# A change to a kernel

A Trainium2 kernel in raw Bass. Each change is traced through the code before it is run; then its result is given, and at the end why.

## The inputs

From the reference program:

~~~python
D_MODEL = 1024
BATCH = 1
SEQ = 512
DEPTH = 2
GRID_W = 64
CTX_LEN = 256
HEAD_DIM = 64
NA_HEADS = 4
NA_WIN_R = 8
NA_WIN_C = 16
ML_HEADS = 4
ML_CONV = 3
ML_CHUNK = 128
MLA_HEADS = 8
MLA_NOPE = 64
MLA_ROPE = 32
MLA_V = 64
Q_LORA = 384
KV_LORA = 256
NA_W = NA_HEADS * HEAD_DIM
ML_W = ML_HEADS * HEAD_DIM
MLA_W = MLA_HEADS * MLA_V
D_MIX = NA_W + ML_W + MLA_W
D_FF = -(-8 * D_MODEL // (3 * 256)) * 256
ROPE_BASE = 10000.0
EPS = 1e-6
Q_BLOCK = 128
NA_SCALE = HEAD_DIM ** -0.5
MLA_SCALE = (MLA_NOPE + MLA_ROPE) ** -0.5
IN_SPLITS = (NA_W, NA_W, NA_W, ML_W, ML_W, ML_W, ML_W, 4 * ML_HEADS, Q_LORA, KV_LORA, MLA_ROPE)
IN_OFFSETS = tuple(sum(IN_SPLITS[:i + 1]) for i in range(len(IN_SPLITS) - 1))
D_IN = sum(IN_SPLITS)
kernel_name = 'hybrid_na_mlstm_mla_dit_block'
_drawn_inputs = setup_inputs
def setup_inputs(seed: int = 0) -> dict:
    key = jax.random.key(seed)
    ks = jax.random.split(key, 24)
    D = D_MODEL
    def nrm(k, shape, s):
        return jax.random.normal(k, shape, jnp.float32) * s
    lin = jnp.linspace(3.0, 6.0, ML_HEADS, dtype=jnp.float32)
    zer = jnp.zeros((ML_HEADS,), jnp.float32)
    gate_base = jnp.concatenate([zer, lin, zer, lin])[None, :]
    return {
        'x': nrm(ks[0], (BATCH, SEQ, D), 1.0),
        'c': nrm(ks[1], (BATCH, D), 1.0),
        'ctx': nrm(ks[2], (BATCH, CTX_LEN, D), 1.0),
        'c_ctx': nrm(ks[3], (D,), 1.0),
        'w_mod': nrm(ks[4], (DEPTH, D, 6 * D), 0.5 * D ** -0.5),
        'b_mod': nrm(ks[5], (DEPTH, 6 * D), 0.02),
        'g_mix': 1.0 + nrm(ks[6], (DEPTH, D), 0.05),
        'g_ffn': 1.0 + nrm(ks[7], (DEPTH, D), 0.05),
        'w_in': nrm(ks[8], (DEPTH, D, D_IN), D ** -0.5),
        'b_gate': gate_base + nrm(ks[9], (DEPTH, 4 * ML_HEADS), 0.1),
        'na_qk_gain': 1.0 + nrm(ks[10], (DEPTH, 2, HEAD_DIM), 0.05),
        'na_rpb': nrm(ks[11], (DEPTH, NA_HEADS, 2 * NA_WIN_R - 1, 2 * NA_WIN_C - 1), 0.2),
        'ml_conv_w': nrm(ks[12], (DEPTH, ML_CONV, 2 * ML_W), ML_CONV ** -0.5),
        'ml_conv_b': nrm(ks[13], (DEPTH, 2 * ML_W), 0.02),
        'ml_head_gain': 1.0 + nrm(ks[14], (DEPTH, ML_HEADS, HEAD_DIM), 0.05),
        'mla_gq': 1.0 + nrm(ks[15], (DEPTH, Q_LORA), 0.05),
        'mla_gkv': 1.0 + nrm(ks[16], (DEPTH, KV_LORA), 0.05),
        'w_uq': nrm(ks[17], (DEPTH, Q_LORA, MLA_HEADS * (MLA_NOPE + MLA_ROPE)), Q_LORA ** -0.5),
        'w_ukv': nrm(ks[18], (DEPTH, KV_LORA, MLA_HEADS * (MLA_NOPE + MLA_V)), KV_LORA ** -0.5),
        'mla_qk_gain': 1.0 + nrm(ks[19], (DEPTH, 2, MLA_NOPE + MLA_ROPE), 0.05),
        'w_out': nrm(ks[20], (DEPTH, D_MIX, D), D_MIX ** -0.5),
        'w_ffn_in': nrm(ks[21], (DEPTH, D, 2 * D_FF), D ** -0.5),
        'w_ffn_out': nrm(ks[22], (DEPTH, D_FF, D), D_FF ** -0.5),
    }
def setup_inputs(seed=0):
    import zlib
    import numpy as np
    out = dict(_drawn_inputs(seed))
    spreads = {}
    factors = {'g_mix': 6.633,
     'na_qk_gain': 8.0,
     'na_rpb': 8.0,
     'ml_conv_b': 36.826,
     'ml_head_gain': 8.0,
     'mla_gq': 8.0,
     'mla_gkv': 8.0,
     'mla_qk_gain': 8.0}
    for name, (base, spread) in spreads.items():
        noise = np.random.default_rng([zlib.crc32(name.encode()), seed]).standard_normal(out[name].shape)
        drawn = base * np.exp(spread * noise) if base else spread * noise
        out[name] = __import__('jax').numpy.asarray(drawn.astype(out[name].dtype))
    for name, factor in factors.items():
        out[name] = (out[name] * factor).astype(out[name].dtype)
    return out
~~~

## The kernel

This version passes the check below. Parts that the changes do not touch are left out, as marked.

~~~python
import concourse.bass as bass
from concourse import mybir
from contextlib import ExitStack
import numpy as np
D_MODEL, SEQ, CTX_LEN, DEPTH = 1024, 512, 256, 2
TOK = CTX_LEN + SEQ
GRID_W, HEAD_DIM = 64, 64
NA_HEADS, NA_WIN_R, NA_WIN_C = 4, 8, 16
ML_HEADS, ML_CHUNK = 4, 128
MLA_HEADS, NOPE, ROPE, V_DIM = 8, 64, 32, 64
QK_DIM = NOPE + ROPE
Q_LORA, KV_LORA = 384, 256
# ... lines 13 to 15 left out
P = 128
KT = D_MODEL // P
# ... lines 18 to 30 left out
UW = 1024
NA_V, NA_QK, NA_OUT = 0, 2, 6
ML_G, ML_QK, ML_O, ML_V, ML_QK1 = 8, 9, 11, 13, 15
MA_CKV, MA_CQ, MA_KR, MA_V, MA_OUT = 17, 19, 22, 25, 30
ML_OUT, MA_HEAD = (23, 26), (24, 27, 28, 29)
# ... lines 36 to 53 left out
RING = 3
RING_AT = 20832
SCOPES = RING_AT + RING * UW + 512
C_GMIX, C_GFFN, C_BMOD = 0, 8, 16
C_NAQ, C_NAK = 64, 66
C_GI, C_GF, C_GM = 67, 68, 69
# ... lines 60 to 67 stand in the diff
    fp32, fp32r, bf16 = mybir.dt.float32, mybir.dt.float32r, mybir.dt.bfloat16
    ALU, ACT, AX = mybir.AluOpType, mybir.ActivationFunctionType, mybir.AxisListType
    es = ExitStack()
    with es:
        def sb(name, shape, dt=fp32, stack=es):
            return stack.enter_context(nc.sbuf_tensor(name, shape, dt))
        def sem(name):
            return es.enter_context(nc.semaphore(name))
        hhi = sb("hhi", [P, KT, TOK], fp32r)
        hlo = sb("hlo", [P, KT, TOK], fp32r)
        whi = sb("whi", [P, 2, UW], fp32r)
        wlo = sb("wlo", [P, 2, UW], fp32r)
        psum = es.enter_context(nc.psum_tensor("psum", [P, 8 * 512], fp32))
        def bank(n):
            return psum[:, 512 * n:512 * n + 512]
# ... lines 83 to 143 left out
        def ma_scope(a):
            d = dict(cqhi=a("cqhi", [P, 3, TOK], fp32r), cqlo=a("cqlo", [P, 3, TOK], fp32r),
                     ckhi=a("ckhi", [P, 2, TOK], fp32r), cklo=a("cklo", [P, 2, TOK], fp32r),
                     sqk=a("masqk", [P, TOK]), sqq=a("masqq", [P, TOK]), kr=a("krraw", [P, TOK]),
# ... lines 148 to 156 left out
        RNG, NRM, NA, ML, MA, FF = (scope(f) for f in (ring_scope, norm_scope, na_scope, ml_scope, ma_scope, ff_scope))
# ... lines 158 to 168 left out
        lc = sb("lc", [P, DEPTH, NCOL])
# ... lines 170 to 182 left out
        xin = [sem(f"xin{k}") for k in range(KT)]
        cin_in, const_in, csil_zero = sem("cond_in"), sem("const_in"), sem("csil_zero")
        cols_in = sem("cols_in")
        rope_in, dirm_read = sem("rope_in"), sem("dirm_read")
        mod0_in = [sem(f"mod0_in{i}") for i in range(MOD_HEAD // 2)]
        ring_in = [sem(f"ring_in{i}") for i in range(RING)]
        small_in, mask_in = sem("small_in"), sem("mask_in")
        raw_full = [sem(f"raw_full{i}") for i in range(RAW)]
        hi_done, lo_done = sem("hi_done"), sem("lo_done")
        w_used = sem("w_used")
        pe_phase, act_phase, dve_phase = sem("pe_phase"), sem("act_phase"), sem("dve_phase")
        act_chain, dve_chain = sem("act_chain"), sem("dve_chain")
        mod_c, mod_row, mod_tr, mod_add = (sem(x) for x in ("mod_halves", "mod_rows", "mod_turned", "mod_added"))
        mod_sums, mod_red = sem("mod_sums"), sem("mod_reduced")
        sq_done, sq_used, st_done = sem("sq_done"), sem("sq_used"), sem("st_done")
        r_done, t_done, h_hi, h_lo = sem("r_done"), sem("t_done"), sem("h_hi"), sem("h_lo")
        s_ps, s_nmx, s_exp, s_rs, s_sc = (sem(x) for x in ("scores", "negmax", "exps", "inv_rowsum", "probs_scaled"))
        t_ps, pt_hi, pt_lo = sem("probsT"), sem("probsT_hi"), sem("probsT_lo")
        pv_ps, o_lo = sem("pv"), sem("o_lo")
        x_free = sem("x_free")
        ff_free = sem("ff_free")
        ff_sa, ff_uf, ff_uhi = sem("ff_silu"), sem("ff_prod"), sem("ff_uhi")
        ev_ps, ev_a = sem("ev_ps"), sem("ev_a")
        out_done = sem("out_done")
        sq2, rs2 = sem("head_squares"), sem("head_rsqrt")
        na_scaled = sem("na_scaled")
        nak_x, nav_x, nav_t, nav_lo = (sem(x) for x in ("na_keys_x", "na_values_out", "na_values_turned", "na_values_lo"))
        bias_ps, bias_ev, o_ps = sem("bias_ps"), sem("bias_ev"), sem("o_ps")
        ml_t, ml_a, ml_d = sem("ml_tensor"), sem("ml_scalar"), sem("ml_vector")
        bank_full = [sem(f"bank_full{i}") for i in range(4)]
# ... lines 213 to 219 stand in the diff
        HG = D_FF // P
        def FFU(j):
            at = 0
            for g, n in enumerate(FF_GROUPS):
                if j < at + n:
# ... lines 225 to 230 left out
        def u0(l, off):
            return l * UNITS + off
# ... lines 233 to 372 left out
        K_PS = psum[:, 512 * 4 + 256:512 * 6]
# ... lines 374 to 389 left out
        def _(sp):
# ... lines 391 to 395 left out
            sp.dma_start(lc[:, :, :], cols).then_inc(cols_in, 16)
# ... lines 397 to 412 left out
            for n in range(0, MOD_HEAD, 2):
# ... lines 414 to 416 left out
                for half in range(2):
                    sp.dma_start(NRM["wm0"][:, HEAD_SLOT[c], 4 * half:4 * half + 4, :],
                                 w_mod[0, c, :, 4 * half:4 * half + 4, :]).then_inc(mod0_in[c], 16)
# ... lines 420 to 450 left out
        def _(pool):
            def lo(u, q, first=False):
# ... lines 453 to 455 left out
                for c in range(0, UW, UW // 4):
                    nc.gpsimd.tensor_tensor(wlo[:, q % 2, c:c + UW // 4], raw[:, q % RAW, c:c + UW // 4],
                                            whi[:, q % 2, c:c + UW // 4], ALU.subtract).then_inc(lo_done, 1)
# ... lines 459 to 464 left out
        def _(act):
            A = nc.scalar.activation
            chain, hi_next, nph, smalls = [0], [0], [0], [0]
            def seq(ins):
                chain[0] += 1
                ins.then_inc(act_chain, 1)
                act.wait_ge(act_chain, chain[0])
            def hi(u, q, first=False):
# ... lines 473 to 476 left out
                A(whi[:, q % 2, :], raw[:, q % RAW, :], ACT.Copy).then_inc(hi_done, 1)
# ... lines 478 to 629 left out
            def ml_act(l, full):
# ... lines 631 to 660 left out
                def v_of(i):
                    act.wait_ge(ml_t, T_(l, f"v{i}"))
                    A(va[:, 2 * i:2 * i + 2, :, 0:64],
                      bank((6, 7, 4)[i]).rearrange("p (t h d) -> p t h d", t=2, h=4), ACT.Copy).then_inc(ml_a, 1)
                def keys_of(pr, name, banks):
                    act.wait_ge(ml_t, T_(l, name))
# ... lines 667 to 676 left out
                act.wait_ge(ml_t, T_(l, "tm"))
# ... lines 678 to 685 left out
                act.wait_ge(ml_t, T_(l, "dec"))
                A(ML["dec"][:, :, :], bank(0)[:, 0:24].rearrange("p (x c) -> p x c", x=4), ACT.Copy).then_inc(ml_a, 1)
                def weights(i):
                    h, cs = ml_unit(l, i)
                    for d in range(2):
                        act.wait_ge(ml_t, T_(l, f"e{'ab'[d]}{i}"))
                        if d == 0 and i >= 2:
                            act.wait_ge(ml_t, T_(l, f"i{i - 2}"))
# ... lines 694 to 714 left out
                for i in range(MLU):
# ... lines 716 to 736 left out
                    if i == 7:
                        act.wait_ge(ml_a, A_(l, "raw_q0"))
                        A(MA["kr"][:, q0:], ML["raw"][:, 2, q0:], ACT.Square).then_inc(ml_a, 1)
# ... lines 740 to 744 left out
                act.wait_ge(ml_t, T_(l, "nk"))
# ... lines 746 to 749 left out
                act.wait_ge(ml_t, T_(l, "nq2"))
# ... lines 751 to 761 left out
            def latent_act(l, full):
# ... lines 763 to 765 left out
                rk, rq = MA["r"][:, 0, :], MA["r"][:, 1, :]
# ... lines 767 to 781 left out
                def v_hi(t):
# ... lines 783 to 785 left out
                    A(v_heads(hhi, t, 1), v[:, :, 1, :], ACT.Copy).then_inc(ma_v, 1)
                def k_square(h):
                    act.wait_ge(k_proj, G(h) + 1)
                    A(MA["sqk"][0:64, :], K_PS[0:64, :], ACT.Square).then_inc(k_sq, 1)
# ... lines 790 to 792 left out
                def k_rsqrt(h):
                    if G(h):
                        act.wait_ge(k_lo, G(h))
                    for x, (c0, c1) in enumerate(((CTX_LEN, TOK), (0, CTX_LEN))):
                        src, b = filled("sumk", h, x)
                        A(rk[:, c0:c1], src[:, 0:c1 - c0], ACT.Ln, bias=eps[:, 0:1], scale=1.0 / QK_DIM).then_inc(bank_free[b], 1)
                    act.wait_ge(bank_free[b], RINGS[l, "sumk", h, 1] // 4 + 1)
                    A(rk, rk, ACT.Exp, scale=-0.5).then_inc(k_r, 1)
                def q_rsqrt(h):
                    if G(h):
                        act.wait_ge(q_lo, G(h))
                    for x, cs in enumerate((XQ, CQ) if full else (XQ,)):
                        src, b = filled("sumq", h, x)
                        A(rq[:, cs], src[:, 0:cs.stop - cs.start], ACT.Ln, bias=eps[:, 0:1],
                          scale=1.0 / QK_DIM).then_inc(bank_free[b], 1)
                    act.wait_ge(bank_free[b], RINGS[l, "sumq", h, 1 if full else 0] // 4 + 1)
                    A(rq[:, 0:qw], rq[:, 0:qw], ACT.Exp, scale=-0.5).then_inc(q_r, 1)
                def k_round(h):
                    act.wait_ge(k_t, G(h) + 1)
                    A(MA["khi"][0:96, h % 2, :], rk[0:96, :], ACT.Copy).then_inc(k_hi, 1)
# ... lines 813 to 831 left out
                def o_round(h, x):
                    cs, ts = (XQ, CQ)[x], (slice(CTX_LEN, TOK), slice(0, CTX_LEN))[x]
                    act.wait_ge(o_mul, o_count(l, h, x) + 1)
                    A(hhi[:, h // 2, ts], MA["of"][:, cs], ACT.Copy).then_inc(o_hi, 1)
# ... lines 836 to 947 left out
        def _(pe):
            mm = nc.tensor.matmul
# ... lines 950 to 959 left out
            def unit(u):
                pe.wait_ge(lo_done, 4 * (u + 1))
                return whi[:, u % 2, :], wlo[:, u % 2, :]
            def tiles_of(x):
                return lambda k: x[:, k, :]
            def feature_unit(u, pair, rr, srch=None, srcl=None, m=P, nk=KT, at=0, done=True, tiles=None, last=None):
                srch, srcl = (tiles_of(hhi), tiles_of(hlo)) if srch is None else (srch, srcl)
                wh, wl = whi[:, u % 2, :], wlo[:, u % 2, :]
# ... lines 968 to 1085 left out
            def na_inputs(l, full):
                ua, ub = u0(l, NA_V), u0(l, NA_V) + 1
                for k in range(KT):
# ... lines 1089 to 1093 left out
                    if k % 4 == 0:
                        wh, wl = unit((ua, ub)[k // 4])
                    pe.wait_ge(h_lo, 16 * l + k + 1)
                    c = 256 * (k % 4)
                    for f in range(2):
                        a = slice(c + P * f, c + P * f + P)
                        mm3(bank(f), wh[:, a], wl[:, a], hhi[:, k, CTX_LEN:], hlo[:, k, CTX_LEN:], k == 0, k == KT - 1)
                        ins = mm3(bank(2 + f)[:, 0:CTX_LEN], wh[:, a], wl[:, a], hhi[:, k, 0:CTX_LEN], hlo[:, k, 0:CTX_LEN],
# ... lines 1102 to 1115 left out
                for g in range(16):
# ... lines 1117 to 1132 left out
                    if k == 0:
                        wh, wl = unit(u + j)
                    for r0, r1 in ranges(full or j):
                        ins = mm3(psum_pair(psum, 2 + j)[:, r0:r1], wh[:, P * k:P * k + P], wl[:, P * k:P * k + P],
                                  hhi[:, k, r0:r1], hlo[:, k, r0:r1], k == 0, k == KT - 1)
# ... lines 1138 to 1143 left out
            def na_second(l, full):
                u = u0(l, NA_QK) + 2
                unit(u)
# ... lines 1147 to 1152 left out
                unit(u + 1)
# ... lines 1154 to 1165 left out
            def att_pe(l):
                steps = PLAN[l, 0] + PLAN[l, 1]
                def scores(s, b, kind, t, a, pr):
# ... lines 1169 to 1173 left out
                    for r0, r1, at in rr:
                        for n, (q, k) in enumerate((("qhi", "khi"), ("qhi", "klo"), ("qlo", "khi"))):
                            for x in range(2):
                                half = slice(64 * x, 64 * x + 64)
                                ins = mm(score_bank(s + x)[:, r0:r1], queries(NA[q][half, pr, :], kind, t),
                                         NA[k][half, pr, r0 + at:r1 + at], start=n == 0, stop=n == 2)
# ... lines 1180 to 1187 left out
                def values(part, s, b, kind, t, a, pr):
                    tiles = (0, 1) if kind == "c" else (0, 1) + NA_VX[t]
                    half = len(tiles) // 2
# ... lines 1191 to 1194 left out
                    for k in (range(half), range(half, 2 * half))[part]:
# ... lines 1196 to 1210 left out
            def ml_pe(l, full):
# ... lines 1212 to 1220 left out
                        nmod[0] += 1
                for i, pair in enumerate((0, 1, 3, 0, 1)):
                    u = u0(l, ML_G) + i
                    unit(u)
                    if i >= 3:
# ... lines 1226 to 1242 stand in the diff
                                                  qk[pr][:, 1, P * c:P * c + P], ident)
                    ins.then_inc(ml_t, 1)
                def turn_out(pr, part, dst):
                    for n, c in enumerate(range(CT, TT) if part == "x" else range(CT)):
                        ins = nc.tensor.transpose(dst[:, P * n:P * n + P], ML["kt"][:, c, P * pr:P * pr + P], ident)
                    ins.then_inc(ml_t, 1)
                def exponents(i):
# ... lines 1250 to 1252 left out
                    for d in range(2):
# ... lines 1254 to 1256 left out
                        mm(dst, selr[:, x:x + P], ML["chi"][:, r0:r0 + w], start=True, stop=False)
                        mm(dst, selr[:, x:x + P], ML["clo"][:, r0:r0 + w], start=False, stop=False)
                        mm(dst, identb[:, :], dirmask[:, d, :].unsqueeze(1).broadcast_to([P, len(cs), P]),
                           start=False, stop=True).then_inc(ml_t, 1)
                def products(i):
# ... lines 1262 to 1265 left out
                    for n, c in enumerate(cs):
                        s = slice(P * c, P * c + P)
                        ins = mm(bank(0)[:, P * n:P * n + P], x[lo:lo + 64, 1, s], x[lo:lo + 64, 0, s], start=True, stop=True)
                    ins.then_inc(ml_t, 1)
                def intra(i):
# ... lines 1271 to 1273 left out
                    for d in range(2):
                        for n, c in enumerate(cs):
                            o = 65 * (len(cs) * d + n)
                            ins = mm(bank(4)[:, o:o + 65], e[:, i % 2, d, P * n:P * n + P], va[:, c, h, :], start=True, stop=True)
                    ins.then_inc(ml_t, 1)
                def inter(i):
# ... lines 1280 to 1284 left out
                    for d in range(2):
                        for n, c in enumerate(cs):
                            o, at = 65 * (len(cs) * d + n), CHUNKS[d].index(c)
                            st = ML["st"][lo:lo + 64, pr, at - 1, d, :] if at else ML["zero"][lo:lo + 64, :]
                            ins = mm(bank(1)[:, o:o + 65], qk[pr][lo:lo + 64, 0, P * c:P * c + P], st, start=True, stop=True)
                    ins.then_inc(ml_t, 1)
                def updates(pr, banks):
                    pe.wait_ge(ml_d, D_(l, f"kw{pr}"))
                    for d in range(2):
                        for n in range(TT - 1):
                            c = CHUNKS[d][n]
                            for a in range(2):
                                ins = mm(banks[d][64 * a:64 * a + 64, 65 * n:65 * n + 65], ML["kw"][:, d, c, 64 * a:64 * a + 64],
                                         va[:, c, 2 * pr + a, :], start=True, stop=True)
                    ins.then_inc(ml_t, 1)
                def latent_piece(j, r):
                    u = u0(l, MA_CKV) + j
                    whole = full or j < 2
                    if r[0]:
                        unit(u)
                        pe.wait_ge(ml_a, A_(l, ("raw_k0", "raw_k1", "raw_q0")[j - 1])) if j else pe.wait_ge(ml_d, D_(l, "s1"))
# ... lines 1306 to 1312 stand in the diff
                mods_one()
                pe.wait_ge(ml_a, A_(l, "ck0"))
                pe.wait_ge(ml_a, A_(l, "o1"))
                turn_keys(0, (bank(2), bank(3)))
                pe.wait_ge(ml_d, D_(l, "rows"))
                for c in range(TT):
# ... lines 1319 to 1321 left out
                ins.then_inc(ml_t, 1)
# ... lines 1323 to 1326 left out
                for x in range(4):
                    ins = mm(bank(0)[:, 6 * x:6 * x + 6], ML["sel2"][:, P * x:P * x + P], ML["small"][:, 3, :], start=True, stop=True)
                ins.then_inc(ml_t, 1)
# ... lines 1330 to 1334 left out
                for i in range(MLU):
# ... lines 1336 to 1338 left out
                    if i == 0:
                        unit(u)
# ... lines 1341 to 1354 left out
                    if i == 1:
                        unit(u + 1)
# ... lines 1357 to 1376 left out
                def sums(src, pair, rr, first, last):
                    for r0, r1 in rr:
                        ins = mm(psum_pair(psum, pair)[:, r0:r1], ones, MA[src][:, r0:r1], start=first, stop=last)
                    return ins
                unit(u0(l, MA_CQ) + 2)
# ... lines 1382 to 1384 left out
                sums("sqq", 3, ranges(True), False, True).then_inc(ml_t, 1)
# ... lines 1386 to 1391 left out
                for j in range(3):
                    pe.wait_ge(ml_a, A_(l, f"sqq{j}"))
                    sums(("kr", "sqk", "sqq")[j], 1, ranges(full), j == 0, j == 2).then_inc(ml_t, 1)
                unit(u0(l, MA_KR))
                pe.wait_ge(ml_a, A_(l, "root_k"))
                feature_unit(u0(l, MA_KR), 3, ranges(True))
            def latent_pe(l, full):
# ... lines 1399 to 1412 left out
                def out_tile(m):
                    u = u0(l, ML_OUT[m // 4])
                    wh, wl = unit(u)
                    if m == 0:
                        pe.wait_ge(ml_d, D_(l, "o1c" if full else "o1x"))
                    for x, (r0, r1) in enumerate(ranges(full)):
                        dst, b = fill("out", m, x)
                        for k in range(2):
                            c = 2 * P * (m % 4) + P * k
                            ins = mm3(dst[:, 0:r1 - r0], wh[:, c:c + P], wl[:, c:c + P], ML["o"][:, k, 0, r0:r1],
# ... lines 1423 to 1446 left out
                def values(h, i):
                    s = lat_step(l, h, i)
                    pe.wait_ge(p_lo, s + 1)
                    if i < TT:
                        if i == 0 and o_count(l, h, 0):
                            pe.wait_ge(o_mul, o_count(l, h, 0) - (1 if full and h else 0))
                        mm3(bank(AV_BANK), v_ones(hhi, h, i), v_ones(hlo, h, i), MA["phi"][:, s % 3, :],
                            MA["plo"][:, s % 3, :], i == 0, i == TT - 1).then_inc(av_x, 1)
                    else:
                        dst, b = fill("avc", h)
                        for k in range(CT):
                            cs = slice(CTX_LEN * k, CTX_LEN * k + CTX_LEN)
                            ins = mm3(dst[:, 0:CTX_LEN], v_ones(hhi, h, k), v_ones(hlo, h, k), MA["phi"][:, s % 3, cs],
                                      MA["plo"][:, s % 3, cs], k == 0, k == CT - 1)
                        ins.then_inc(bank_full[b], 1)
                def v_tile(t):
                    wh, wl = unit(u0(l, MA_V))
                    dst, b = fill("v", t)
                    for k in range(2):
                        ts, c = slice(P * t, P * t + P), slice(512 * k, 512 * k + 512)
                        mm(dst, MA["ckhi"][:, k, ts], wh[:, c], start=k == 0, stop=False)
                        mm(dst, MA["cklo"][:, k, ts], wh[:, c], start=False, stop=False)
                        ins = mm(dst, MA["ckhi"][:, k, ts], wl[:, c], start=False, stop=k == 1)
                    ins.then_inc(bank_full[b], 1)
                def k_project(h):
                    wh, wl = unit(u0(l, MA_HEAD[h // 2]))
                    if h == 0:
                        pe.wait_ge(ml_d, D_(l, "latents"))
                    if G(h):
                        pe.wait_ge(k_t, G(h))
                    for r0, r1 in ranges(True):
                        if r0 == 0 and G(h):
                            pe.wait_ge(q_read, G(h))
                        for k in range(2):
                            c = 512 * (h % 2) + 384 + 64 * k
                            ins = mm3(K_PS[0:64, r0:r1], wh[:, c:c + 64], wl[:, c:c + 64],
                                      MA["ckhi"][:, k, r0:r1], MA["cklo"][:, k, r0:r1], k == 0, k == 1)
                    ins.then_inc(k_proj, 1)
                def q_project(h):
                    wh, wl = unit(u0(l, MA_HEAD[h // 2]))
                    if G(h):
                        pe.wait_ge(q_read, G(h))
                    for r0, r1 in ranges(full):
# ... lines 1490 to 1495 stand in the diff
                                      MA["cqhi"][:, k, r0:r1], MA["cqlo"][:, k, r0:r1], k == 0, k == 2)
                    ins.then_inc(q_proj, 1)
                    if h % 2:
                        pe.drain().then_inc(w_used, 1)
                def k_sums(h):
                    pe.wait_ge(k_sq, G(h) + 1)
                    for x, (r0, r1) in enumerate(ranges(True)):
                        dst, b = fill("sumk", h, x)
                        mm(dst[:, 0:r1 - r0], ones[0:96, :], MA["sqk"][0:96, r0:r1], start=True, stop=True).then_inc(bank_full[b], 1)
                def q_sums(h):
                    pe.wait_ge(q_sq, G(h) + 1)
                    for x, cs in enumerate((XQ, CQ) if full else (XQ,)):
                        dst, b = fill("sumq", h, x)
                        mm(dst[:, 0:cs.stop - cs.start], ones[0:96, :], MA["sqq"][0:96, cs], start=True, stop=True)\
                            .then_inc(bank_full[b], 1)
                def max_scores(h, t):
                    dst, b = fill("max", h, t)
                    mm(dst, MA["qhi"][0:96, h % 2, P * t:P * t + P], MA["khi"][0:96, h % 2, CTX_LEN:TOK],
                       start=True, stop=True).then_inc(bank_full[b], 1)
                def max_context(h, pair):
# ... lines 1516 to 1519 left out
                    for x in range(2):
                        t = 2 * pair + x
                        ins = mm(dst[:, CTX_LEN * x:CTX_LEN * x + CTX_LEN], MA["qhi"][0:96, h % 2, P * t:P * t + P],
                                 MA["khi"][0:96, h % 2, 0:CTX_LEN], start=True, stop=True)
                    ins.then_inc(bank_full[b], 1)
                def max_row(h, x):
                    dst, b = fill("row", h, x)
                    pe.wait_ge(col_max, (2 * G(h) if full else MLA_HEADS * (DEPTH - 1) + G(h)) + x + 1)
                    for t in range(2 if x else 4):
                        c = 12 + t if x else 8 + t
                        ins = mm(dst[96:97, P * t:P * t + P], MA["mx"][:, c:c + 1], ident, start=True, stop=True)
# ... lines 1531 to 1597 left out
            def ff_in_unit(u, par, ab, full, quarters=False):
                wh, wl = (whi[:, u % 2, :], wlo[:, u % 2, :]) if quarters else unit(u)
# ... lines 1600 to 1605 left out
                for i, (r0, r1) in enumerate(rr):
                    for k in range(KT):
# ... lines 1608 to 1610 left out
                        ins = mm3(dst[:, r0 - q0:r1 - q0], wh[:, c:c + P], wl[:, c:c + P],
                                  hhi[:, k, r0:r1], hlo[:, k, r0:r1], k == 0, k == KT - 1)
                ins.then_inc(w_used, 1)
            def ff_first(l, full):
# ... lines 1615 to 1620 left out
                w = (unit(u), unit(u + 1))
# ... lines 1622 to 1676 left out
        def _(dve):
            V = nc.vector
            chain, nph, taken = [0], [0], [0]
            def seq(ins):
                chain[0] += 1
                ins.then_inc(dve_chain, 1)
                dve.wait_ge(dve_chain, chain[0])
# ... lines 1684 to 1783 left out
            def na_query(l, pr, full):
# ... lines 1785 to 1787 left out
                V.scalar_tensor_tensor(t[:, q0:], psum_pair(psum, 2)[:, q0:], lc[:, l, C_NAQ:C_NAQ + 1],
                                       NA["r"][:, q0:], ALU.mult, ALU.mult).then_inc(na_scaled, 1)
# ... lines 1790 to 1893 left out
            def ml_dve(l, full):
# ... lines 1895 to 1911 left out
                V.tensor_scalar(rows[:, 1, :], psum_pair(psum, 0)[64:100, :], lc[0:36, l, C_GM:C_GM + 1],
                                lc[0:36, l, C_GF:C_GF + 1], ALU.mult, ALU.add).then_inc(ml_d, 1)
                def conv(pr, a, u, pair):
# ... lines 1915 to 1921 left out
                    seq(V.drain())
# ... lines 1923 to 1965 left out
                def states(pr, banks):
                    dve.wait_ge(ml_t, T_(l, f"u{pr}"))
                    for n in range(TT - 1):
                        for d in range(2):
                            u, c = banks[d][:, 65 * n:65 * n + 65], CHUNKS[d][n]
                            x = 2 * d + pr
                            if n:
                                ins = V.scalar_tensor_tensor(st[:, pr, n, d, :], st[:, pr, n - 1, d, :],
                                                             ML["dec"][:, x, c:c + 1], u, ALU.mult, ALU.add)
                            else:
                                ins = V.tensor_copy(st[:, pr, 0, d, :], u)
                        if n < TT - 2:
                            seq(ins)
                    ins.then_inc(ml_d, 1)
                def weigh(i):
# ... lines 1981 to 1983 left out
                    dve.wait_ge(ml_t, T_(l, f"p{i}"))
                    V.scalar_tensor_tensor(e[:, i % 2, :, 0:w], bank(0)[:, 0:w].unsqueeze(1).broadcast_to([P, 2, w]),
                                           HEAD_DIM ** -0.5, e[:, i % 2, :, 0:w], ALU.mult, ALU.mult).then_inc(ml_d, 1)
                def join(i):
# ... lines 1988 to 1990 left out
                    dve.wait_ge(ml_t, T_(l, f"x{i}"))
                    for d in range(2):
                        ins = V.tensor_tensor(hs[:, d, :, :], bank(1)[:, 65 * n * d:65 * n * d + 65 * n].rearrange("p (c n) -> p c n", c=n),
                                              tm[:, k0:k0 + n, 1, 32 * d + h:32 * d + h + 1].broadcast_to([P, n, 65]), ALU.mult)
# ... lines 1995 to 1998 left out
                def normalize(h):
                    dve.wait_ge(ml_d, D_(l, f"ad{2 * h + 1}"))
                    x, dn = hin[:, h % 2, :, c0:, :], den[:, :, c0:]
                    seq(V.scalar_tensor_tensor(dn, x[:, :, :, 64], -1.0, x[:, :, :, 64], ALU.mult, ALU.max))
                    for d in range(2):
                        ins = V.tensor_tensor(dn[:, d, :], dn[:, d, :], tm[:, c0:, 2, 32 * d + h], ALU.max)
                    seq(ins)
                    seq(V.reciprocal(dn, dn))
                    seq(V.tensor_tensor(x[:, :, :, 0:64], x[:, :, :, 0:64],
                                        dn.unsqueeze(3).broadcast_to([P, 2, TT - c0, 64]), ALU.mult))
# ... lines 2009 to 2014 left out
                def scale_head(h):
                    dve.wait_ge(ml_a, A_(l, f"rs{h}"))
                    V.tensor_tensor(kt[:, c0:, 64 * h:64 * h + 64], ML["hsum"][:, h % 2, c0:, :],
                                    ML["ssq"][:, c0:].unsqueeze(2).broadcast_to([P, TT - c0, 64]), ALU.mult).then_inc(ml_d, 1)
                def gate(pr, part, src):
                    dve.wait_ge(ml_t, T_(l, f"ht{pr}{part}"))
                    cs = slice(CTX_LEN, TOK) if part == "x" else slice(0, CTX_LEN)
                    of, o = ML["of"][:, cs], ML["o"]
                    seq(V.scalar_tensor_tensor(of, src[:, 0:cs.stop - cs.start], lc[:, l, C_HG + pr:C_HG + pr + 1],
                                               ML["osig"][:, pr, cs], ALU.mult, ALU.mult))
# ... lines 2025 to 2057 left out
                def scaled(j):
# ... lines 2059 to 2061 left out
                    V.scalar_tensor_tensor(src[:, p0:], src[:, p0:], lc[:, l, col:col + 1], MA["r"][:, n, p0:],
                                           ALU.mult, ALU.mult).then_inc(ml_d, 1)
# ... lines 2064 to 2072 left out
            def rotate(x):
                V.tensor_tensor(MA["rt"][64:96, :], x[96:128, :], tab[96:128, :], ALU.mult)
                seq(V.tensor_tensor(x[64:96, :], x[64:96, :], tab[64:96, :], ALU.mult))
                return V.tensor_tensor(x[64:96, :], x[64:96, :], MA["rt"][64:96, :], ALU.add)
            def latent_dve(l, full):
# ... lines 2078 to 2080 left out
                rk, rq, mx = MA["r"][:, 0, :], MA["r"][:, 1, :], MA["mx"]
# ... lines 2082 to 2085 left out
                def probs_lo(h, i):
# ... lines 2087 to 2092 left out
                    if not rounds_twice(i):
                        seq(V.tensor_copy(MA["phi"][:, s % 3, :], MA["p"][:, s % 2, :]))
                    V.tensor_tensor(MA["plo"][:, s % 3, :], MA["p"][:, s % 2, :], MA["phi"][:, s % 3, :],
                                    ALU.subtract).then_inc(p_lo, 1)
                def v_lo(t):
                    at = RINGS[l, "v", t]
                    dve.wait_ge(ma_v, TT * l + t + 1)
                    v = bank(RING_BANKS[at % 4]).rearrange("p (j a n) -> p j a n", j=MLA_HEADS // 2, a=2)
                    V.tensor_tensor(v_heads(hlo, t, 0), v[:, :, 0, :], v_heads(hhi, t, 0), ALU.subtract)
# ... lines 2102 to 2109 stand in the diff
                                           ALU.mult, ALU.mult).then_inc(q_read, 1)
                    dve.wait_ge(q_read, G(h) + 1)
                    rotate(rq[:, XQ]).then_inc(q_t, 1)
                def k_rest(h):
                    dve.wait_ge(k_hi, G(h) + 1)
                    V.tensor_tensor(MA["klo"][0:96, h % 2, :], rk[0:96, :], MA["khi"][0:96, h % 2, :], ALU.subtract).then_inc(k_lo, 1)
# ... lines 2116 to 2131 left out
                def o_scale(h, x):
# ... lines 2133 to 2138 left out
                    if x == 0:
                        V.tensor_tensor(MA["of"][ro, cs], bank(AV_BANK)[ro, :], MA["rec"][ro, cs], ALU.mult).then_inc(o_mul, 1)
                    else:
                        at = RINGS[l, "avc", h]
                        seq(V.tensor_tensor(MA["of"][ro, cs], bank(RING_BANKS[at % 4])[ro, 0:CTX_LEN], MA["rec"][ro, cs], ALU.mult))
                        V.drain().then_inc(bank_free[at % 4], 1)
                        V.drain().then_inc(o_mul, 1)
                def o_rest(h, x):
                    cs, ts = (XQ, CQ)[x], (slice(CTX_LEN, TOK), slice(0, CTX_LEN))[x]
                    dve.wait_ge(o_hi, o_pairs(l, h, x) + 1)
                    V.tensor_tensor(hlo[:, h // 2, ts], MA["of"][:, cs], hhi[:, h // 2, ts], ALU.subtract)
                def out_add(m):
                    for x, (r0, r1) in enumerate(ranges(full)):
                        src, b = filled("out", m, x)
                        V.scalar_tensor_tensor(xres[:, m, r0:r1], src[:, 0:r1 - r0], mods[:, l, 16 + m, cls(r0):cls(r0) + 1],
                                               xres[:, m, r0:r1], ALU.mult, ALU.add).then_inc(bank_free[b], 1)
                def rope_key():
                    dve.wait_ge(ml_a, A_(l, "kk"))
# ... lines 2157 to 2163 stand in the diff
                    rope_key()
                    q_scale(0)
                    k_scale(0)
                    v_lo(0)
                    v_lo(1)
# ... lines 2169 to 2228 left out
            def mod_product(n):
# ... lines 2230 to 2232 left out
                for half in range(2):
                    h = 2 * (e - MOD_HEAD) + half
                    dve.wait_ge(ring_in[h % RING], 16 * (h // RING + 1))
                    for j in range(4):
                        if half or j:
                            dve.wait_ge(mod_sums, 8 * n + 4 * half + j)
                        for c in range(2):
                            acc, k = FF["macc"][:, n % 2, c, :], 4 * half + j
                            w, x = RNG["wm"][:, h % RING, j, :], csil[:, k, c:c + 1]
                            if k:
                                ins = V.scalar_tensor_tensor(acc, w, x, acc, ALU.mult, ALU.add)
                            else:
                                ins = V.tensor_scalar(acc, w, x, None, ALU.mult)
                        ins.then_inc(mod_sums, 1)
                    V.drain().then_inc(mod_c, 1)
            def ff_dve(l, full):
                q0 = 0 if full else CTX_LEN
                j0 = 0
                for g, n in enumerate(FF_GROUPS):
                    b, bo = u0(l, FF_IN[g]), u0(l, FF_OUT[g])
                    gj, gx = l * HG + j0, l * XPL + (2 + g) * KT
                    for j in range(j0, j0 + n):
                        uf, hi_, lo_ = FF["uf"][:, j % 2, q0:], FF["uhi"][:, j - j0, q0:], FF["ulo"][:, j - j0, q0:]
                        dve.wait_ge(ff_sa, l * HG + j + 1)
                        V.tensor_tensor(uf, FF["sa"][:, j % 2, q0:], ff_psum(j % 2, 1, full), ALU.mult).then_inc(ff_uf, 1)
# ... lines 2258 to 2265 left out
                    for m in range(KT):
                        dve.wait_ge(w_used, bo + m + 1)
                        for r0, r1 in ranges(full):
                            ins = V.scalar_tensor_tensor(xres[:, m, r0:r1], psum_pair(psum, m % 2)[:, r0:r1],
                                                         mods[:, l, 40 + m, cls(r0):cls(r0) + 1],
                                                         xres[:, m, r0:r1], ALU.mult, ALU.add)
# ... lines 2272 to 2288 left out
            def constants():
# ... lines 2290 to 2292 left out
                seq(V.tensor_scalar(lc[:, :, C_NAQ:C_NAQ + 2], lc[:, :, C_NAQ:C_NAQ + 2],
                                    HEAD_DIM ** -0.5, None, ALU.mult))
            for l in range(DEPTH):
                full = l < DEPTH - 1
                norm_phase(l, 0, True)
                seq(V.drain())
# ... lines 2299 to 2312 left out
                seq(V.drain())
                ff_dve(l, full)
                barrier()
def weight_units(w_in, w_uq, w_ukv, w_out, w_ffn_in, w_ffn_out):
# ... lines 2317 to 2324 left out
    for l in range(DEPTH):
# ... lines 2326 to 2330 left out
        for half in range(2):
            put(NA_V + half, wi[:, 4 * half:4 * half + 4, o_v:o_v + na])
            put(ML_V + half, wi[:, 4 * half:4 * half + 4, o_ml + 2 * ml:o_ml + 3 * ml])
# ... lines 2334 to 2349 left out
        r[:, :, NOPE:QK_DIM] = wi[:, :, o_kr:o_kr + ROPE]
        r[:, :, QK_DIM:QK_DIM + h2] = wi[:, :, o_kr + h2:o_kr + ROPE]
        r[:, :, QK_DIM + h2:] = wi[:, :, o_kr:o_kr + h2]
        put(MA_KR, r)
        uq = rows(w_uq[l]).reshape(P, Q_LORA // P, MLA_HEADS, QK_DIM)
        uq = np.concatenate([uq, uq[..., NOPE + h2:], uq[..., NOPE:NOPE + h2]], axis=-1)
        ukv = rows(w_ukv[l]).reshape(P, KV_LORA // P, MLA_HEADS, NOPE + V_DIM)
        put(MA_V, ukv[..., NOPE:])
        for j in range(MLA_HEADS // 2):
            put(MA_HEAD[j], uq[:, :, 2 * j], ukv[:, :, 2 * j, :NOPE], uq[:, :, 2 * j + 1], ukv[:, :, 2 * j + 1, :NOPE])
# ... lines 2360 to 2375 left out
def columns(g_mix, g_ffn, b_mod, na_qk_gain, b_gate, ml_conv_w, ml_conv_b, ml_head_gain, mla_gq, mla_gkv, mla_qk_gain):
    c = np.zeros((P, DEPTH, NCOL), np.float32)
    tiles = lambda v: v.reshape(-1, P).T
    for l in range(DEPTH):
# ... lines 2380 to 2391 left out
                c[:, l, C_CONV + 4 * i + j] = ml_conv_w[l, j, P * i:P * i + P]
            c[:, l, C_CONV + 4 * i + 3] = ml_conv_b[l, P * i:P * i + P]
        c[:, l, C_HG:C_HG + 2] = tiles(ml_head_gain[l].reshape(-1))
        c[:, l, C_CQ:C_CQ + 3] = tiles(mla_gq[l])
        c[:, l, C_CKV:C_CKV + 2] = tiles(mla_gkv[l])
        for n, col in ((0, C_MQ), (1, C_MK)):
# ... lines 2398 to 2403 stand in the diff
    f[:, 0:P] = np.eye(P)
    f[:, P:2 * P] = 1.0
    for a in range(2):
        f[64 * a:64 * a + 64, 2 * P + 64 * a:2 * P + 64 * a + 64] = 1.0
    for i in range(4):
        for j in range(NDC):
# ... lines 2410 to 2437 left out
def arrays_of(x, c, ctx, c_ctx, w_mod, b_mod, g_mix, g_ffn, w_in, b_gate, na_qk_gain, na_rpb, ml_conv_w, ml_conv_b,
              ml_head_gain, mla_gq, mla_gkv, w_uq, w_ukv, mla_qk_gain, w_out, w_ffn_in, w_ffn_out):
# ... lines 2440 to 2445 left out
    return {
# ... lines 2447 to 2450 left out
        "cols": columns(*(n(a) for a in (g_mix, g_ffn, b_mod, na_qk_gain, b_gate, ml_conv_w, ml_conv_b, ml_head_gain,
                                         mla_gq, mla_gkv, mla_qk_gain))),
# ... lines 2453 to 2466 left out
~~~

## The check

Each version is built for the chip and then run in the instruction-level simulator with its race detector on. The run must end, and the outputs must be finite and agree with the reference within bounds. A version can fail by a data race, a semaphore race, a deadlock, NaN or inf, wrong values, a read of memory that it has not written, or a refusal by the build. The simulator fills memory that was never written with NaN and refuses most reads of bytes that still belong to an earlier tile.

## Change 1, to the kernel above

~~~diff
--- before.py
+++ after.py
@@ -60,8 +60,8 @@
 C_CONV = 70
 C_HG = 86
 C_CQ, C_CKV = 88, 91
-C_MQ, C_MK = 93, 94
-NCOL = 95
+C_MQ, C_MK, C_MKS = 93, 94, 95
+NCOL = 96
 def psum_pair(ps, n):
     return ps[:, 1024 * n + 256:1024 * n + 1024]
 def build(nc, x_t, c_t, w_mod, w_stream, cols, rpb, c_f32, c_rope, c_gate, c_dir, out):
@@ -213,7 +213,7 @@
         bank_free = [sem(f"bank_free{i}") for i in range(4)]
         k_proj, q_proj, k_sq, q_sq = sem("k_projected"), sem("q_projected"), sem("k_squares"), sem("q_squares")
         k_r, q_r, k_t, q_t = sem("k_rsqrt"), sem("q_rsqrt"), sem("k_scaled"), sem("q_scaled")
-        q_read = sem("q_psum_read")
+        q_read, kr_kept = sem("q_psum_read"), sem("key_rope_kept")
         k_hi, q_hi, k_lo, q_lo = sem("k_hi"), sem("q_hi"), sem("k_lo"), sem("q_lo")
         p_lo, av_x, col_max = sem("p_lo"), sem("values_x"), sem("col_max")
         o_rec, o_mul, o_hi, ma_v = sem("o_inverse"), sem("o_scaled"), sem("o_hi"), sem("v_hi")
@@ -1226,17 +1226,20 @@
                         pe.wait_ge(ml_d, D_(l, ("gates", "cv0")[i - 3]))
                     feature_unit(u, pair, ranges(full or i < 3))
                     mods_one()
-                (ah, al), (bh, bl) = unit(u0(l, ML_V)), unit(u0(l, ML_V) + 1)
+                uv = u0(l, ML_V)
+                def v_part(t, half):
+                    dst = bank((6, 7, 4)[t // 2])[:, 256 * (t % 2):256 * (t % 2) + 256]
+                    wh, wl = whi[:, (uv + half) % 2, :], wlo[:, (uv + half) % 2, :]
+                    for k in range(4 * half, 4 * half + 4):
+                        c = 256 * (k % 4)
+                        mm(dst, hhi[:, k, P * t:P * t + P], wh[:, c:c + 256], start=k == 0, stop=False)
+                        mm(dst, hlo[:, k, P * t:P * t + P], wh[:, c:c + 256], start=False, stop=False)
+                        ins = mm(dst, hhi[:, k, P * t:P * t + P], wl[:, c:c + 256], start=False, stop=k == KT - 1)
+                    return ins
                 def v_tiles(b):
-                    for t in (2 * b, 2 * b + 1):
-                        dst = bank((6, 7, 4)[b])[:, 256 * (t % 2):256 * (t % 2) + 256]
-                        for k in range(KT):
-                            wh, wl = (ah, al) if k < 4 else (bh, bl)
-                            c = 256 * (k % 4)
-                            mm(dst, hhi[:, k, P * t:P * t + P], wh[:, c:c + 256], start=k == 0, stop=False)
-                            mm(dst, hlo[:, k, P * t:P * t + P], wh[:, c:c + 256], start=False, stop=False)
-                            ins = mm(dst, hhi[:, k, P * t:P * t + P], wl[:, c:c + 256], start=False, stop=k == KT - 1)
-                    ins.then_inc(ml_t, 1)
+                    v_part(2 * b, 1)
+                    v_part(2 * b + 1, 0)
+                    v_part(2 * b + 1, 1).then_inc(ml_t, 1)
                 def turn_keys(pr, banks):
                     for c in range(TT):
                         ins = nc.tensor.transpose(banks[c // 4][:, P * (c % 4):P * (c % 4) + P],
@@ -1306,7 +1309,12 @@
                         feature_unit(u, 3, [r], done=not whole)
                     elif whole:
                         feature_unit(u, 3, [r])
+                unit(uv)
+                v_part(4, 0)
                 pe.wait_ge(ml_d, D_(l, "ck0"))
+                v_part(0, 0)
+                v_part(2, 0)
+                unit(uv + 1)
                 v_tiles(0)
                 mods_one()
                 v_tiles(1)
@@ -1490,6 +1498,8 @@
                         cs = XQ if r0 else CQ
                         if r0 == 0:
                             pe.wait_ge(k_sq, G(h) + 1)
+                            if h == 0:
+                                pe.wait_ge(kr_kept, l + 1)
                         for k in range(3):
                             c = 512 * (h % 2) + P * k
                             ins = mm3(Q_PS[:, cs], wh[:, c:c + P], wl[:, c:c + P],
@@ -2102,8 +2112,8 @@
                     V.tensor_tensor(v_heads(hlo, t, 1), v[:, :, 1, :], v_heads(hhi, t, 1), ALU.subtract).then_inc(bank_free[at % 4], 1)
                 def k_scale(h):
                     dve.wait_ge(k_r, G(h) + 1)
-                    V.scalar_tensor_tensor(rk[0:64, :], K_PS[0:64, :], lc[0:64, l, C_MK:C_MK + 1], rk[0:64, :], ALU.mult, ALU.mult)
-                    V.tensor_tensor(rk[64:96, :], MA["kr"][64:96, :], rk[64:96, :], ALU.mult).then_inc(k_t, 1)
+                    V.scalar_tensor_tensor(rk[0:96, :], K_PS[0:96, :], lc[0:96, l, C_MKS:C_MKS + 1], rk[0:96, :],
+                                           ALU.mult, ALU.mult).then_inc(k_t, 1)
                 def q_scale(h):
                     dve.wait_ge(q_r, G(h) + 1)
                     V.scalar_tensor_tensor(rq[:, 0:qw], Q_PS[:, 0:qw], lc[:, l, C_MQ:C_MQ + 1], rq[:, 0:qw],
@@ -2157,7 +2167,8 @@
                     x = ML["raw2"][:, 1, :]
                     seq(V.tensor_scalar(x[64:128, :], x[64:128, :], lc[64:128, l, C_MK:C_MK + 1], None, ALU.mult))
                     seq(rotate(x[:, CTX_LEN:TOK]))
-                    V.tensor_copy(MA["kr"][64:96, :], x[64:96, :])
+                    V.tensor_copy(K_PS[64:96, :], x[64:96, :]).then_inc(kr_kept, 1)
+                    dve.wait_ge(kr_kept, l + 1)
                 def lead_in():
                     for m in range(4):
                         out_add(m)
@@ -2398,6 +2409,7 @@
             g = mla_qk_gain[l, n]
             h2 = ROPE // 2
             c[:, l, col] = np.concatenate([g, g[NOPE + h2:], g[NOPE:NOPE + h2]])
+        c[0:NOPE, l, C_MKS], c[NOPE:QK_DIM, l, C_MKS] = mla_qk_gain[l, 1, 0:NOPE], 1.0
     return c
 def tables():
     f = np.zeros((P, MASKS_AT + 256 * NA_X), np.float32)
~~~

### Trace

1. The diff, hunk by hunk.
 - `NCOL` goes 95 to 96, with new column `C_MKS` = 95.
 - A new semaphore `kr_kept` is added.
 - `v_tiles` is rebuilt on `v_part(t, half)`, writing banks 6, 7, 4 from weight slots `(uv + half) % 2`.
 - `v_part(4, 0)`, `v_part(0, 0)` and `v_part(2, 0)` are hoisted, and `unit(uv)` and `unit(uv + 1)` move with them.
 - `q_project` gains a wait on `kr_kept` at head 0.
 - `k_scale` becomes one instruction over `K_PS[0:96]`.
 - `rope_key` copies into `K_PS[64:96]` instead of `MA["kr"][64:96]`.
 - `columns` fills `C_MKS`.

2. Column 95. `lc` has shape `[P, DEPTH, NCOL]`, the host array is `np.zeros((P, DEPTH, NCOL))`, and the DMA moves `lc[:, :, :]` whole. `c[0:NOPE, l, C_MKS]` receives the key gain on rows 0..63 and `c[NOPE:QK_DIM, ...]` receives 1.0 on rows 64..95. `k_scale` reads rows 0..95, so all are written. Growth is 8 bytes per partition. The exact SBUF sum cannot be formed from the printed lines.

3. `v_part` arithmetic. For t = 0, half 0 runs k = 0..3 with `start=k == 0`, and half 1 runs k = 4..7 with `stop=k == KT - 1`. The column is c = 256*(k % 4), as before. Slot `(uv + 0) % 2` holds unit uv and the other slot holds uv+1, matching what `unit` returned. The sums contain the same 24 products per tile.

4. Does a start in a shared bank break an open group? The Trainium skill's PSUM page says `first_mm` clears the written bits over the whole 2 KiB bank in the quadrants written, so two groups open in one bank and quadrant, both begun with `first_mm`, would lose a partial sum. Bank 6: `v_part(0,0)` opens columns 0..255, then `v_tiles(0)` runs `v_part(0,1)`, finishing tile 0, and only then does `v_part(1,0)` start in columns 256..511. Bank 7 is the same with tiles 2 and 3. Bank 4: `v_part(4,0)` opens, and `v_tiles(2)` first completes tile 4 and then opens tile 5. Each bank holds one open group at a time among these calls, so the clearing is harmless.

5. Does something between `v_part(4,0)` and `v_part(4,1)` touch bank 4? Printed PE writes in that span are banks 6 and 7 and `turn_keys(0, (bank(2), bank(3)))`. The banks of `mods_one` and of the row transposes stand in left-out lines, as does the call of `v_tiles(2)`. The printed lines show no other bank 4 user in the span.

6. Is bank 4 free at the hoisted write, ahead of the `ck0` wait? The feature units go to pairs 0, 1, 3, 0, 1. Pair n starts at column 1024n+256, so these are banks 0, 1, 2, 3, 6, 7. Pair 3 (i = 2) is what `ck0` guards, and tiles 0 and 2, which go to banks 6 and 7, stay after that wait. Bank 4 belongs to pair 2. Before this point PE has waited for `gates` and `cv0`, which the Vector queue, in FIFO order, reaches after its earlier work. The printed lines show no pending reader of bank 4.

7. Weights. `unit(uv)` waits `lo_done >= 4*(uv + 1)` ahead of `v_part(4,0)`. `unit(uv + 1)` stands ahead of `v_tiles(0)`, the first use of half 1. Half 0 is still read by `v_part(2b + 1, 0)`, as late as `v_tiles(2)`, and the old tile loop also read unit uv that late. Each `v_tiles` increments `ml_t` once, on its last matmul, and the hoisted parts increment nothing, so every `T_` count stands. PE completes matmuls in order, so that increment covers the earlier parts.

8. Key rope rows in PSUM. `K_PS` covers columns 2304..3071: 256 columns in bank 4 and 512 in bank 5, 768 in all = TOK. `k_project` writes `K_PS[0:64]`, M = 64, thus quadrants 0 and 1. Rows 64..95 are quadrant 2. The PSUM page says unwritten bytes keep their data and only bits are cleared. So the copy made once per layer survives eight heads, provided no other write lands there.

9. Could `q_project` overwrite or collide? Its output covers all 128 partitions. The definition of `Q_PS` is left out. The existing waits (`k_sq` before the r0 == 0 range, `q_read` before K's r0 == 0 range) indicate that the context columns share bank 4 with K and the x columns do not share its banks. A start there clears bits and not data. The old `k_scale` already read `K_PS[0:64]` in the same position.

10. Is the Vector write at `rope_key` ordered against that PE write in bank 4, quadrant 2? At l = 0, full, the context range waits `kr_kept >= 1` after `k_sq`. The copy increments it on completion, so the two are ordered. At l = 1 the ranges are x only, so no context write occurs and no wait is needed. At h >= 1, `k_project` waits `k_t` of the previous head, `k_sq` follows that, and `q_project`'s context write follows `k_sq`; so the previous `k_scale` read is over.

11. Does the same head's `k_scale` read collide with `q_project(h)`? `k_scale(h)` waits `k_r`, which needs the `sumk` fills by PE. The calling order on PE is left out, but the new read has the same columns and the same gate as the old one, and PE's output covered the old quadrants as well, so adding quadrant 2 opens no new window.

12. Does the copy collide with `k_project(0)` or `k_square(0)`, which nothing orders against it? Both use quadrants 0 and 1 of banks 4 and 5, while the copy uses quadrant 2. The PSUM page reports different quadrants of one bank running clean. Earlier ML users of bank 4 were evacuated by ScalarE and VectorE ahead of `kk` and of the `out_add` calls. That closes it.

13. Deadlock question: PE at `q_project(0)` waits for `rope_key`, which waits for `kk` (a ScalarE event from the ML phase) and stands behind `out_add(0..3)`. Units order `ML_OUT[0]` = 23 before `MA_HEAD[0]` = 24, so PE issues those four tiles first. `rope_key` stands before `q_scale(0)`, so it needs nothing from Q. No cycle.

14. Values and legality. Rows 64..95 now give kr * 1.0 * rk, the old product. The gain is applied once, in `rope_key`. `k_scale` has one PSUM tensor input, one SBUF tensor and an SBUF scalar, all starting at partition 0. The copy is fp32, a 4-byte dtype, as the PSUM page asks of Vector writes. `dve.wait_ge(kr_kept, l + 1)` closes the copy's read-after-write: counts 1 and 2 over the two layers, with one incrementer. `k_t` still rises once per head.

15. Forecast: no fault follows from the printed lines. The riskiest new access is the Vector copy into `K_PS[64:96]` beside PE's full-height context write in bank 4, closed by `pe.wait_ge(kr_kept, l + 1)`. The remaining doubt is a left-out user of bank 4 between the two halves of tile 4. The version should pass.

Verdict before the run: it passes the check (chance of passing: 79 in 100).

### Result

The version passed the check. It also gave the right result on a Trainium2 chip.

## Why change 1 passed

A near version failed with a data race:

~~~text
PsumBankConflict: PSUM bank conflict (core 0): PE WRITE(psum) and the earlier DVE WRITE(psum) both use PSUM bank 4, partitions 64-95, and nothing orders them: the earlier instruction is DVE instruction #430 and engine PE is only synchronized with DVE instructions through #421.
Prior Instruction I-16606 : DVE TensorCopy wait:S[dve_chain]>=88 out=[dt.float32@psum_set+264448:[[4096, 32], [1, 768]]] in=[dt.float32@maraw2_set+99072:[[1536, 32], [1, 768]]]  update:S[dve_chain]++1
[cut]
~~~

From that version to this one:

~~~diff
--- before.py
+++ after.py
@@ -214,5 +214,5 @@
         k_proj, q_proj, k_sq, q_sq = sem("k_projected"), sem("q_projected"), sem("k_squares"), sem("q_squares")
         k_r, q_r, k_t, q_t = sem("k_rsqrt"), sem("q_rsqrt"), sem("k_scaled"), sem("q_scaled")
-        q_read = sem("q_psum_read")
+        q_read, kr_kept = sem("q_psum_read"), sem("key_rope_kept")
         k_hi, q_hi, k_lo, q_lo = sem("k_hi"), sem("q_hi"), sem("k_lo"), sem("q_lo")
         p_lo, av_x, col_max = sem("p_lo"), sem("values_x"), sem("col_max")
@@ -1499,4 +1499,6 @@
                         if r0 == 0:
                             pe.wait_ge(k_sq, G(h) + 1)
+                            if h == 0:
+                                pe.wait_ge(kr_kept, l + 1)
                         for k in range(3):
                             c = 512 * (h % 2) + P * k
@@ -2166,5 +2168,6 @@
                     seq(V.tensor_scalar(x[64:128, :], x[64:128, :], lc[64:128, l, C_MK:C_MK + 1], None, ALU.mult))
                     seq(rotate(x[:, CTX_LEN:TOK]))
-                    seq(V.tensor_copy(K_PS[64:96, :], x[64:96, :]))
+                    V.tensor_copy(K_PS[64:96, :], x[64:96, :]).then_inc(kr_kept, 1)
+                    dve.wait_ge(kr_kept, l + 1)
                 def lead_in():
                     for m in range(4):
~~~

The weakest place is the Vector copy `V.tensor_copy(K_PS[64:96, :], x[64:96, :])`. It writes partitions 64-95 of banks 4 and 5, and the context range of `q_project(0)` writes all 128 partitions of bank 4. PE's other wait there, `k_sq`, follows only the K projection and its square on ScalarE, so it says nothing about this Vector copy. What orders the pair is `.then_inc(kr_kept, 1)` on the copy and `pe.wait_ge(kr_kept, l + 1)` under `if r0 == 0` and `if h == 0`.

The near version differs in just those lines: its copy went through `seq`, which raises `dve_chain`, a semaphore Vector itself waits on. The message names that DVE TensorCopy, with `S[dve_chain]++1`, against a PE write in bank 4, partitions 64-95, with PE synchronized only through DVE #421 while the copy is #430. The message cuts off the PE instruction; the context write of `q_project(0)` is the likely one, since the added wait sits there and the run then passes.

The deciding rule is the PSUM skill page's: two engines on one bank and quadrant must be ordered by a semaphore. The split V accumulation holds because each bank has one open group at a time among the printed calls.

The trace in hindsight. Step 10 decided it, naming the pair and the `kr_kept` wait. Recounted, the banks in step 6 stand: from 1024n+256, pair 1 spans columns 1280 to 2047, so pairs 0, 1 and 3 cover banks 0, 1, 2, 3, 6 and 7 as listed, and bank 4 belongs to pair 2. 

Steps 5 and 6 rested on left-out lines (`mods_one`, the call of `v_tiles(2)`, earlier readers of bank 4); the pass settles both for the simulator, and the chip gave the right result. Step 9 inferred the layout of `Q_PS`, which is not printed; the message agrees that PE writes bank 4, partitions 64-95. Step 11 leaned on an unseen PE call order.

To carry over. When a value is moved from SBUF into spare partitions of a PSUM bank, look for every matmul by the tensor engine that covers those partitions of that bank, and check that something orders it behind the write, such as a wait there or earlier on a semaphore raised by the very write; one that only the writing engine waits for does not by itself.
